# A change to a kernel

A Trainium2 kernel in Tile. Each change is traced through the code before it is run; then its result is given, and at the end why.

## The inputs

From the reference program:

~~~python
D_MODEL = 2048
BATCH = 1
SEQ = 512
DEPTH = 1
N_META = 16
CONV_K = 4
GDN_HEADS = 8
GDN_DK = 128
GDN_DV = 128
GDN_CHUNK = 64
GLA_HEADS = 4
GLA_DK = 128
GLA_DV = 256
GLA_CHUNK = 16
GLA_GATE_RANK = 16
GLA_GATE_NORMALIZER = 16.0
GDN_QK = GDN_HEADS * GDN_DK
GDN_V = GDN_HEADS * GDN_DV
GLA_QK = GLA_HEADS * GLA_DK
GLA_V = GLA_HEADS * GLA_DV
MIX_WIDTH = GDN_V + GLA_V
D_FF = -(-8 * D_MODEL // (3 * 256)) * 256
IN_SPLITS = (2 * GDN_QK + GDN_V, GDN_V, GDN_HEADS, GDN_HEADS, GLA_QK, GLA_QK, GLA_V, GLA_V, GLA_GATE_RANK)
D_IN = sum(IN_SPLITS)
IN_OFFSETS = tuple(int(i) for i in np.cumsum(IN_SPLITS)[:-1])
NORM_EPS = 1e-6
kernel_name = "hybrid_gdn_gla_meta_block"
_first_inputs = setup_inputs
_narrow_inputs = setup_inputs
~~~

The reference program's inputs, by name, type and shape:

~~~text
x: float32 [1, 512, 2048]
meta_tokens: float32 [16, 2048]
attn_norm_w: float32 [1, 2048]
w_in: float32 [1, 2048, 7200]
gdn_conv_w: float32 [1, 4, 3072]
gdn_a_log: float32 [1, 8]
gdn_dt_bias: float32 [1, 8]
gdn_norm_w: float32 [1, 128]
gla_gate_w2: float32 [1, 16, 512]
gla_gate_b: float32 [1, 512]
gla_norm_w: float32 [1, 256]
w_out: float32 [1, 2048, 2048]
ffn_norm_w: float32 [1, 2048]
w_gate: float32 [1, 2048, 5632]
w_up: float32 [1, 2048, 5632]
w_down: float32 [1, 5632, 2048]
final_norm_w: float32 [2048]
~~~

## The kernel

This version passes the check below. Parts that the changes do not touch are left out, as marked.

~~~python
import math
from contextlib import ExitStack
import concourse.bass as bass
import concourse.tile as tile
from concourse import mybir
from concourse.masks import make_identity
from concourse._compat import with_exitstack
F32 = mybir.dt.float32
F32R = mybir.dt.float32r
I32 = mybir.dt.int32
AF = mybir.ActivationFunctionType
ALU = mybir.AluOpType
AX = mybir.AxisListType.X
PSUM = bass.MemoryType.PSUM
DRAM = bass.MemoryType.DRAM
P = 128
D = 2048
KT = D // P
NM = 16
T = 512
NT = T // P
L = NM + T
HL = L // 2
DFF = 5632
EPS = 1e-6
GH, DK = 8, 128
LH = 4
O_Q, O_K, O_V, O_Z, O_A = 0, 1024, 2048, 3072, 4096
O_LQ, O_LK, O_LV, O_LR, O_LO = 4112, 4624, 5136, 6160, 7184
NCH = 5
AR = 21
TB = 11
RAW = 2
WB = 3
DMA_NS = (500, 3500)
SEM_NS = 140
WARM = 9
ORDER = "q0 k0 a0 v0 q1 k1 v1 q2 k2 v2 q3 k3 v3 Q0 V0 V1 Q1 V2 V3 z0 z1 z2 z3 R0 R1 R2 R3"
ZC = 1
EAGER = 1
LATE = 3
SPARE = 2
LIM = 6500
SP_CONV = 2
SP_GLA = 2
SQ = 1
SG = 1
INV = 2
PTB = 8
UB = 3
N2S = 22
KBLK = (12, 12, 10, 6, 4)
CS = [NM] + [P] * 4
CO = [0] + [NM + P * i for i in range(4)]
class Clock:
    now = 0.0
    last = None
    dma = 0.0
    chain = 0.0
class Paced:
    def __init__(self, eng, clock, fixed, rate):
        self.eng, self.clock, self.fixed, self.rate = eng, clock, fixed, rate
        self.end = 0.0
    def __getattr__(self, name):
        f, ck = getattr(self.eng, name), self.clock
        def issue(*args, **kw):
            out = kw.get("out", args[0] if args else None)
            if name == "dma_start":
                ck.dma = max(ck.dma + DMA_NS[0], ck.chain + DMA_NS[1])
            elif self.rate is None:
                n = math.prod(out.shape[1:])
                if name == "transpose":
                    cost = max(n / 2.4 + 13, 109)
                elif kw["rhs"].dtype == F32R:
                    cost = max(n / 2.4 + 13, 109)
                else:
                    cost = 2 * max(n / 1.2 + 4, 111)
                ck.now += cost
                ck.chain = max(ck.chain, ck.now) + SEM_NS
            elif hasattr(out, "shape"):
                hop = SEM_NS - 60 if ck.last is not self else 0
                ck.last = self
                self.end = max(self.end, ck.now, ck.chain + hop) + self.fixed + math.prod(out.shape[1:]) / self.rate
                ck.chain = self.end + 60
            return f(*args, **kw)
        return issue
@with_exitstack
def tile_block(
    ctx: ExitStack, tc: tile.TileContext,
    x, meta, attn_w, w_in, conv_w, a_log, dt_bias, gdn_w, w2, gate_b, gla_w,
    w_out, ffn_w, w_gate, w_up, w_down, final_w, out,
):
    nc = tc.nc
    clock = Clock()
    V, A, G, PE, SP = (Paced(*a) for a in (
        (nc.vector, clock, 157, 0.96), (nc.scalar, clock, 210, 1.2), (nc.gpsimd, clock, 200, 0.5),
        (nc.tensor, clock, 0, None), (nc.sync, clock, 0, 1.0)))
    mm = PE.matmul
    LN_EXP = "natural_log_exp_and_others"
    def pool(stack, name, **kw):
        return stack.enter_context(tc.tile_pool(name=name, bufs=kw.pop("bufs", 1), **kw))
    const = pool(ctx, "const")
    wp = pool(ctx, "wp")
    psD = pool(ctx, "psD", bufs=4, space=PSUM)
    psM = pool(ctx, "psM", bufs=4, space=PSUM)
    dram = pool(ctx, "dram", bufs=2, space=DRAM)
    sMx, sAr, sNB, sNA = ExitStack(), ExitStack(), ExitStack(), ExitStack()
    mx = pool(sMx, "mx")
    ar = pool(sAr, "ar", bufs=AR)
    npB = pool(sNB, "npB")
    npA = pool(sNA, "npA", side="right")
    def pd(name):
        return psD.tile([P, 512], F32, name=name, tag="d")
    def pm(name):
        return psM.tile([P, 512], F32, name=name, tag="m")
    live, promised = [0], [0]
    def ta(name, w=L):
        live[0] += 1
        return ar.tile([P, 536], F32, name=name, tag="a")[:, 0:w]
    def tb(name, dt=F32):
        return mx.tile([P, 2, P], dt, name=name, tag="b", bufs=TB)
    def two(ap):
        return ap.rearrange("p (h c) -> p h c", h=2)
    def flat(ap):
        return ap.rearrange("p a b -> p (a b)")
    tasks = []
    lim = [LIM]
    def tick():
        for t in list(tasks):
            if max(V.end, A.end) > clock.now + lim[0]:
                break
            if t[1] <= clock.now:
                step(t)
        clock.chain = clock.now
    def step(t):
        clock.chain = clock.now
        clock.dma = 0.0
        t[1] = math.inf
        try:
            t[1] = (next(t[0]) or 0) + max(clock.chain, clock.dma)
        except StopIteration:
            tasks.remove(t)
    def spawn(gen):
        tasks.append([gen, 0])
    def drain():
        while tasks:
            clock.now += 500
            tick()
    def need(ok):
        stop = clock.now + 1e6
        while not ok():
            assert clock.now < stop
            clock.now += 200
            tick()
    hooks = []
    flags = set()
    def until(f):
        while f not in flags:
            yield
    def free(n):
        live[0] -= n
    def room(n, spare):
        while live[0] + n > AR - spare:
            yield
    def room_now(n):
        promised[0] -= n
        need(lambda: live[0] + n <= AR)
    held = {}
    def acquire(tag, n=1):
        while held.get(tag, 0) >= n:
            yield
        held[tag] = held.get(tag, 0) + 1
    def release(tag):
        held[tag] -= 1
    granules = []
    state = {"dma": 0, "split": 0}
    def grow(i):
        while len(granules) <= i and jobs:
            next_job()
    def fetch(i, eng=A):
        grow(i)
        while state["dma"] <= min(i, len(granules) - 1):
            g = granules[state["dma"]]
            pl, tag, n = g.get("place", (None, "raw", RAW))
            g["raw"] = (pl or wp).tile([P, g["kk"], g["cols"]], F32, name="raw", tag=tag, bufs=n)
            for ap, c in g["loads"]:
                eng.dma_start(out=g["raw"][:, :, c:c + ap.shape[-1]], in_=ap)
            state["dma"] += 1
    def split(i):
        grow(i)
        while state["split"] <= min(i, len(granules) - 1):
            fetch(state["split"])
            g = granules[state["split"]]
            state["split"] += 1
            raw = g.pop("raw")
            if "split" in g:
                g["w"] = g["split"](raw)
                continue
            last_split()
            h = wp.tile([P, g["kk"], g["cols"]], F32R, name="wh", tag="wh", bufs=WB)
            l = wp.tile([P, g["kk"], g["cols"]], F32R, name="wl", tag="wl", bufs=WB)
            A.copy(out=h, in_=raw)
            V.tensor_tensor(out=l, in0=raw, in1=h.bitcast(F32), op=ALU.subtract)
            g["w"] = (h, l)
    def run_granules(a, b):
        for i in range(a, b):
            g = granules[i]
            split(i + WB - 2)
            fetch(i + WB + RAW - 2)
            for n, u in enumerate(g["units"]):
                u(*g["w"])
                clock.chain = clock.now
                if n == (5 if hooks else 0):
                    split(i + WB - 1)
                if hooks:
                    hooks.pop(0)()
                else:
                    tick()
            split(i + WB - 1)
            g.pop("w", None)
            if g["after"]:
                g["after"]()
    A.preload_act_table_set(LN_EXP)
    ident = const.tile([P, P], F32, name="ident")
    make_identity(nc, ident)
    onesR = const.tile([P, P], F32R, name="onesR")
    ones = onesR.bitcast(F32)
    one_c = const.tile([P, 1], F32, name="one_c")
    V.memset(one_c, 1.0)
    V.tensor_copy(out=onesR, in_=one_c.to_broadcast([P, P]))
    eps_c = const.tile([P, 1], F32, name="eps_c")
    V.memset(eps_c, EPS)
    eps_q = const.tile([P, 1], F32, name="eps_q")
    V.memset(eps_q, EPS * DK)
    colA = const.tile([P, P], F32, name="colA")
    colB = const.tile([P, 8], F32, name="colB")
    rowsA, rowsB = flat(tb("rowsA"))[:, 0:P], tb("rowsB")
    rowsB = flat(rowsB)[:, 0:P]
    mt = [mx.tile([P, 4, 2, P], F32, name="nt", tag="nt", bufs=2).rearrange("p a b c -> p (a b c)") for _ in range(2)]
# ... lines 240 to 247 left out
    tri = mx.tile([P, P], F32, name="tri")
    suR = mx.tile([P, P], F32R, name="suR")
    su = suR.bitcast(F32)
    hi64 = mx.tile([P, 1], F32, name="hi64")
    rowm = mx.tile([P, NCH], F32, name="rowm")
    bd32 = mx.tile([P, P], F32, name="bd32")
    lm = {s: mx.tile([P, 64], F32, name=f"lm{s}") for s in (1, 2, 4, 8, 16, 32, 64)}
    alog_b = mx.tile([P, GH], F32, name="alog_b")
    dtb_b = mx.tile([P, GH], F32, name="dtb_b")
    z64 = mx.tile([P, 2, P], F32, name="z64")
    z128 = mx.tile([P, 2, P], F32, name="z128")
    idd = dram.tile([33, 32], F32, name="idd", tag="idd", bufs=1)
    ntms = [mx.tile([32, 2, 32], F32, name=f"ntm{i}") for i in range(2)]
    GROUPS = [(slice(32 * g, 32 * g + 32), slice(0, 32)) for g in range(3)]
    GROUPS += [(slice(96 + 2 * g, 98 + 2 * g), slice(32, 34)) for g in range(3)]
    y0 = mx.tile([102, 11, 32], F32, name="y0")
    def t_consts():
# ... lines 265 to 275 left out
        def blocks(dst, step, w):
            n, m = dst.shape[1:]
            G.affine_select(out=dst, in_=ones[:, 0:n * m].rearrange("p (n m) -> p n m", m=m),
                            pattern=[[-step, n], [0, m]], compare_op=ALU.is_ge, fill=0.0, base=0, channel_multiplier=1)
            G.affine_select(out=dst, in_=dst, pattern=[[step, n], [0, m]], compare_op=ALU.is_ge, fill=0.0,
                            base=w - 1, channel_multiplier=-1)
# ... lines 282 to 301 left out
        V.tensor_copy(out=colB, in_=cps[:, 0:8])
        flags.add("consts")
    def rstd_of(dst, ssq, n):
        A.activation(out=dst, in_=ssq, func=AF.Ln, bias=eps_c[0:ssq.shape[0]], scale=1.0 / n)
        A.activation(out=dst, in_=dst, func=AF.Exp, scale=-0.5)
    def row_bcast(*jobs):
        for _, cols, dg in jobs:
            n, t = cols.shape
            V.tensor_tensor(out=dg[0:n, 0:t * n].rearrange("p (t n) -> p t n", n=n),
                            in0=ident[0:n, None, 0:n].to_broadcast([n, t, n]),
                            in1=cols.unsqueeze(2).to_broadcast([n, t, n]), op=ALU.mult)
        yield
        for dst, cols, dg in jobs:
            n, t = cols.shape
            ps = pm("rb")
            mm(out=ps[:, 0:t * n], lhsT=ones[0:n, :], rhs=dg[0:n, 0:t * n], start=True, stop=True)
            V.tensor_copy(out=dst, in_=ps[:, 0:t * n])
    nA = [npA.tile([P, 8, L], F32R, name=f"nA{i}") for i in range(2)]
    nB = [npB.tile([P, 8, L], F32R, name=f"nB{i}") for i in range(2)]
    def nk(k):
        return [(nA if k < 8 else nB)[i][:, k % 8, :] for i in range(2)]
    R1 = const.tile([P, L], F32, name="R1")
    xv = x.rearrange("b (t p) d -> p (b t) d", p=P)
    ssq = const.tile([P, NT, 4], F32, name="ssq")
    ssm4 = const.tile([NM, 4], F32, name="ssm4")
    ssm = const.tile([NM, 1], F32, name="ssm")
    rs4 = const.tile([P, NT], F32, name="rs4")
    xq = [[ta(f"x{g}_{t}", 512) for t in range(NT)] for g in range(4)]
    def load_x(g):
        for t in range(NT):
            SP.dma_start(out=xq[g][t], in_=xv[:, t, 512 * g:512 * g + 512])
    def n_meta():
        mps = pm("mps")
        for k in range(KT):
            PE.transpose(out=mps[:, NM * k:NM * k + NM], in_=mt[k // 8][0:NM, P * (k % 8):P * (k % 8) + P],
                         identity=ident[0:NM, 0:NM])
        mtmp = flat(tb("mtmp")).rearrange("p (k c) -> p k c", c=NM)
        V.tensor_tensor(out=mtmp, in0=mps[:, 0:256].rearrange("p (k c) -> p k c", c=NM),
                        in1=aw.unsqueeze(2).to_broadcast([P, KT, NM]), op=ALU.mult)
        for i, n in enumerate((nA, nB)):
            A.copy(out=n[0][:, :, 0:NM], in_=mtmp[:, 8 * i:8 * i + 8, :])
            V.tensor_tensor(out=n[1][:, :, 0:NM], in0=mtmp[:, 8 * i:8 * i + 8, :],
                            in1=n[0][:, :, 0:NM].bitcast(F32), op=ALU.subtract)
    n_done = [0]
    def n_tile(k):
        ps = pm("xT")
        for t in range(NT):
            PE.transpose(out=ps[:, P * t:P * t + P], in_=xq[k // 4][t][:, P * (k % 4):P * (k % 4) + P],
                         identity=ident)
        h, l = nk(k)
        A.activation(out=h[:, NM:L], in_=ps, func=AF.Copy, scale=aw[:, k:k + 1])
        V.scalar_tensor_tensor(out=l[:, NM:L], in0=ps, scalar=aw[:, k:k + 1], in1=h[:, NM:L].bitcast(F32),
                               op0=ALU.mult, op1=ALU.subtract)
        n_done[0] = k + 1
    def junk():
        return mx.tile([P, L], F32, name="sg1", tag="sg1", bufs=SG)[:, 0:512]
    def x_sq(g, t):
        A.activation(out=junk(), in_=xq[g][t], func=AF.Square, accum_out=ssq[:, t, g:g + 1])
    def m_sq(g):
        A.activation(out=junk()[0:NM], in_=mt[g // 2][0:NM, 512 * (g % 2):512 * (g % 2) + 512], func=AF.Square,
                     accum_out=ssm4[:, g:g + 1])
    def t_norm():
        V.tensor_reduce(out=rs4, in_=ssq, axis=AX, op=ALU.add)
        V.tensor_reduce(out=ssm, in_=ssm4, axis=AX, op=ALU.add)
        rstd_of(rs4, rs4, D)
        rstd_of(ssm, ssm, D)
        yield
        yield from row_bcast((R1[:, 0:NM], ssm, mx.tile([P, L], F32, name="dg", tag="sg1", bufs=SG)),
                             (R1[:, NM:L], rs4, mx.tile([P, L], F32, name="dg", tag="sq", bufs=SQ)))
        flags.add("R1")
    w_in_v = w_in[0].rearrange("(k p) c -> p k c", p=P)
    def job(loads, evac, full=True, cols=256, mw=P, kk=4, after=None, mid=None, begin=None, hv=None):
# ... lines 374 to 376 left out
        def unit(ct, k, i):
            def f(wh, wl):
# ... lines 379 to 389 left out
                if k == KT - 1:
                    need(lambda: "R1" in flags)
                    for hi, (a, b) in enumerate(hv):
                        evac(ct, bank[ct][hi][0:mw, 0:b - a], a, b)
# ... lines 394 to 399 left out
    def r1_evac(dst):
        def ev(ct, ps, a, b):
            V.tensor_tensor(out=dst[ct][:, a:b], in0=ps, in1=R1[0:ps.shape[0], a:b], op=ALU.mult)
        return ev
    tokc = mx.tile([P, NCH, 32], F32, name="tokc")
    gT = mx.tile([P, NCH, GH], F32, name="gT")
    gTH = mx.tile([P, NCH, GH], F32R, name="gTH")
    gTL = mx.tile([P, NCH, GH], F32R, name="gTL")
    bT = mx.tile([P, NCH, GH], F32, name="bT")
    t1 = mx.tile([P, NCH, GH], F32, name="t1")
    t2 = mx.tile([P, NCH, GH], F32, name="t2")
    nea = mx.tile([P, GH], F32, name="nea")
    exg = mx.tile([P, 3, NCH, GH], F32, name="exg")
    neg_egc = mx.tile([P, NCH, GH], F32, name="neg_egc")
    abT = mx.tile([64, L], F32, name="abT")
    def ab_job():
        hv = [(0, HL), (HL, L)]
        bank = []
        def split_ab(raw):
            w = wp.tile([P, 8, 64], F32R, name="wab", tag="wh", bufs=WB)
            A.copy(out=w[:, :, 0:32], in_=raw)
            V.tensor_tensor(out=w[:, :, 32:64], in0=raw, in1=w[:, :, 0:32].bitcast(F32), op=ALU.subtract)
            return (w,)
        def unit(k):
            def f(w):
                if k == 0:
                    bank.extend(pd("dn") for _ in hv)
                n_h, n_l = nk(k)
                for rows, mov, first in ((32, n_l, False), (64, n_h, False)) if k else ((64, n_h, True), (32, n_l, False)):
                    for ps, (a, b) in zip(bank, hv):
                        mm(out=ps[0:rows, 0:HL], lhsT=w[:, k % 8, 0:rows], rhs=mov[:, a:b], start=first,
                           stop=(k == KT - 1 and rows == 64))
                if k == KT - 1:
                    for ps, (a, b) in zip(bank, hv):
                        V.tensor_tensor(out=abT[:, a:b], in0=ps[0:64, 0:HL], in1=R1[0:64, a:b], op=ALU.mult)
                    spawn(t_ab())
            return f
# ... lines 437 to 440 left out
    def t_ab():
# ... lines 442 to 473 left out
        V.tensor_scalar(out=neg_egc, in0=exg[:, 0], scalar1=-1.0, scalar2=None, op0=ALU.mult)
        flags.add("ab")
    OM = [None] * 16
    mixd = dram.tile([KT, P, T], F32, name="mixd", tag="mixd", bufs=1)
    def t_silu(t, w):
        yield from acquire("sg1", SG)
        sg = mx.tile([P, L], F32, name="sg1", tag="sg1", bufs=SG)[:, 0:w]
# ... lines 481 to 491 left out
    def squares(t, w):
        sH = mx.tile([P, L], F32R, name="sqH", tag="sqH", bufs=SQ)[:, 0:w]
        sL = mx.tile([P, L], F32R, name="sqL", tag="sqL", bufs=SQ)[:, 0:w]
        sq = mx.tile([P, L], F32, name="sq", tag="sq", bufs=SQ)[:, 0:w]
        A.activation(out=sq, in_=t, func=AF.Square)
        A.copy(out=sH, in_=sq)
        yield
        V.tensor_tensor(out=sL, in0=sq, in1=sH.bitcast(F32), op=ALU.subtract)
        return sq, (sH, sL)
    pres = {}
    def gdn_job(j, gi):
        def begin():
            room_now(2)
            pres[j, gi] = [ta("pre", L + 3) for _ in range(2)]
            for p_ in pres[j, gi]:
                G.memset(p_[:, 0:3], 0.0)
        def ev(ct, ps, a, b):
            V.tensor_tensor(out=pres[j, gi][ct][:, 3 + a:3 + b], in0=ps, in1=R1[:, a:b], op=ALU.mult)
        hv = ((NM - 4, 270), (270, L)) if gi == 0 else None
        job([((O_Q, O_K, O_V)[gi] + 256 * j, 256, 0)], ev, begin=begin, hv=hv,
            after=lambda: flags.add(("pre", j, gi)))
    def t_conv(j, gi, h, res):
        t = 8 * gi + 2 * j + h
# ... lines 515 to 529 left out
        if gi < 2:
# ... lines 531 to 547 left out
            release("sq")
        flags.add(("conv", j, gi, h))
    def blk(ap, odd):
        return ap.rearrange("p h (a b c) -> p h a b c", a=2, b=2)[:, :, :, odd, :]
    def t_pair(j):
# ... lines 553 to 557 left out
        for gi in range(2):
            for h in range(2):
                yield from until(("conv", j, gi, h))
        flags.add(("qk", j))
        yield from until("ab")
        dn = dram.tile([38, 32, 32], F32, name="dn", tag="dn")
        dy = dram.tile([34, 33, 32], F32, name="dy", tag="dy")
        yield from acquire("nt", 2)
        nt = mx.tile([P, 4, 2, P], F32, name="nt", tag="nt", bufs=2)
        ntm = ntms[j % 2]
        PTs = []
        def decays(c):
            n = CS[c]
            g2 = []
            for gx in (gTH, gTL):
                t = tb("g2", F32R)
                G.tensor_tensor(out=t[0:n, :, 0:n], in0=tri[0:n, None, 0:n].to_broadcast([n, 2, n]),
                                in1=gx[0:n, c, hs:hs + 2].bitcast(F32).unsqueeze(2).to_broadcast([n, 2, n]),
                                op=ALU.mult)
                g2.append(t)
            return g2
        g2 = decays(0)
        yield
        for c in range(NCH):
# ... lines 582 to 613 left out
            if c > 0:
                pt = mx.tile([P, 2, P], F32, name="pt", tag="pt", bufs=PTB)
# ... lines 616 to 623 left out
            yield
        flags.add(("decays", j))
        for b in range(4):
            SP.dma_start(out=dn[8 * b:8 * b + 8].rearrange("x s c -> s x c"),
                         in_=nt[32 * b:32 * b + 32, :, :, 32 * b:32 * b + 32].rearrange("p c h x -> p (c h) x"))
        yield from acquire("inv")
        bl = mx.tile([102, 32, 32], F32, name="bl", tag="bl")
        y = mx.tile([102, 11, 32], F32, name="y", tag="y")
        tmp = mx.tile([102, 128], F32, name="tmp", tag="tmp")
# ... lines 633 to 645 left out
        yield
        flags.add(("inv", j))
        if j > 0:
            yield from until(("scan", j - 1))
# ... lines 650 to 652 left out
        yc = mx.tile([P, 8, 32], F32, name="yc", tag="yc")
        xc = mx.tile([P, 8, 32], F32, name="xc", tag="xc")
        ym = mx.tile([32, 2, 32], F32, name="ym", tag="ym")
# ... lines 656 to 661 left out
        S = mx.tile([P, 2, P], F32, name="S", tag="S")
        ready = {}
        def prepare(c):
            n, o = CS[c], CO[c]
            if c > 0:
                i = c - 1
                yx = mx.tile([P, 2, 320], F32, name="yx", tag="yx", bufs=2)
# ... lines 669 to 709 left out
        def scan(c):
            n, o = CS[c], CO[c]
            kt, vt, ys = ready.pop(c)
            r = vt
            if c > 0:
# ... lines 715 to 748 left out
        def t_prepare():
            for h in range(2):
                yield from until(("conv", j, 2, h))
            for c in range(NCH):
                if c > 1:
                    yield from until(("scanned", j, c - 2))
                yield from prepare(c)
                yield
                if c == NCH - 1:
                    free(2)
                flags.add(("prepared", j, c))
        spawn(t_prepare())
        for c in range(NCH):
            yield from until(("prepared", j, c))
            yield from scan(c)
            flags.add(("scanned", j, c))
            if c > 0:
                release("pt")
            yield
        flags.add(("scan", j))
        free(2)
        OM[hs:hs + 2] = [t[:, NM:L] for t in q]
# ... lines 771 to 774 left out
    def t_norm_o(tiles):
        ps = None
        for i, t in enumerate(tiles):
            yield from acquire("sq", SQ)
            rs, pair = yield from squares(t, T)
            yield
            if i == 0:
                ps = pm("on")
            for pi, sq in enumerate(pair):
                mm(out=ps, lhsT=onesR, rhs=sq, start=(i == 0 and pi == 0), stop=(i == len(tiles) - 1 and pi == 1))
            if i < len(tiles) - 1:
                release("sq")
        rstd_of(rs, ps, P * len(tiles))
        yield
        for t in tiles:
            V.tensor_tensor(out=t, in0=t, in1=rs, op=ALU.mult)
        release("sq")
        yield
    zss = {}
    def gate_job(base, j, **kw):
        def begin():
            room_now(2)
            zss[base, j] = [ta("zt", T) for _ in range(2)]
        def ev(ct, ps, a, b):
            V.tensor_tensor(out=zss[base, j][ct], in0=ps, in1=R1[:, a:b], op=ALU.mult)
        kw.setdefault("after", lambda: flags.add(("z", base, j)))
        job([((O_Z if base == 0 else O_LR) + 256 * j, 256, 0)], ev, full=False, begin=begin, **kw)
    def t_gate(base, j):
        yield from until(("z", base, j))
        zs = zss.pop((base, j))
        for z in zs:
            yield from t_silu(z, T)
        for i in range(2):
            om = OM[base + 2 * j + i]
            V.scalar_tensor_tensor(out=om, in0=om, scalar=gdnw if base == 0 else colB[:, 1 + i:2 + i], in1=zs[i],
                                   op0=ALU.mult, op1=ALU.mult)
            SP.dma_start(out=mixd[base + 2 * j + i], in_=om)
            yield
        free(4)
        flags.add(("mix", base, j))
    lqk, lvs = {}, {}
    def gla_qk_job(j):
        def beginq():
            room_now(4)
            lqk[j] = [ta("lq", T) for _ in range(2)], [ta("lk") for _ in range(2)]
        def evq(ct, ps, a, b):
            V.scalar_tensor_tensor(out=lqk[j][0][ct], in0=ps, scalar=float(DK) ** -0.5, in1=R1[:, a:b],
                                   op0=ALU.mult, op1=ALU.mult)
        def evk(ct, ps, a, b):
            V.tensor_tensor(out=lqk[j][1][ct][:, a:b], in0=ps, in1=R1[:, a:b], op=ALU.mult)
        job([(O_LQ + 256 * j, 256, 0)], evq, full=False, begin=beginq)
        job([(O_LK + 256 * j, 256, 0)], evk, after=lambda: flags.add(("lk", j)))
    def gla_v_job(h):
        def begin():
            room_now(2)
            lvs[h] = [ta("lv") for _ in range(2)]
        def ev(ct, ps, a, b):
            V.tensor_tensor(out=lvs[h][ct][:, a:b], in0=ps, in1=R1[:, a:b], op=ALU.mult)
        job([(O_LV + 256 * h, 256, 0)], ev, begin=begin, after=lambda: flags.add(("lv", h)))
    def t_gla(h):
        yield from until(("lk", h // 2))
        if h > 0:
            yield from until(("levels", h - 1))
        q, k = (t[h % 2] for t in lqk[h // 2])
        gb = colB[:, 3 + h:4 + h]
        w2h = flat(tb("w2h"))[0:48, 0:DK]
        V.memset(w2h, 0.0)
        for o in (0, 32):
            SP.dma_start(out=w2h[o:o + NM], in_=w2[0, :, DK * h:DK * h + DK])
        yield
        yield from room(4, SP_GLA)
        F, Gx = ta("F"), ta("Gx")
        e = ta("le")
        G.memset(Gx, 0.0)
        for a, b in ((0, HL), (HL, L)):
            ps = pm("lg")
            mm(out=ps[:, 0:HL], lhsT=w2h, rhs=abT[0:48, a:b], start=True, stop=True)
            A.activation(out=e[:, a:b], in_=ps[:, 0:HL], func=AF.Abs, bias=gb)
            V.tensor_scalar(out=F[:, a:b], in0=ps[:, 0:HL], scalar1=gb, scalar2=0.0, op0=ALU.add, op1=ALU.min)
            yield
        A.activation(out=e, in_=e, func=AF.Exp, scale=-1.0)
        A.activation(out=e, in_=e, func=AF.Ln, bias=one_c)
        yield
        V.tensor_tensor(out=F, in0=F, in1=e, op=ALU.subtract)
        free(1)
        sc = ta("sc", T)
        scv = sc.rearrange("p (c x) -> p c x", x=P)
        kx = k[:, NM:L]
        ps = pm("sc")
        for c in range(4):
            mm(out=ps[:, P * c:P * c + P], lhsT=kx[:, P * c:P * c + P], rhs=q[:, P * c:P * c + P],
               start=True, stop=True)
        V.tensor_tensor(out=scv, in0=ps.rearrange("p (c x) -> p c x", x=P),
                        in1=ident[:, None, :].to_broadcast([P, 4, P]), op=ALU.mult)
        yield from acquire("nt", 2)
        kst = mx.tile([P, 4, 2, P], F32, name="nt", tag="nt", bufs=2).rearrange("p a b c -> p (a b c)")
        kss = [kst[:, 0:T], kst[:, T:2 * T]]
        G.memset(kst, 0.0)
        s = 1
        while s <= 64:
            lo = 0 if s <= 8 else NM
            bv = lambda ap, s=s: ap.rearrange("p (n two s) -> p n two s", two=2, s=s)
            cv = lambda ap, s=s: ap.rearrange("p (n s) -> p n s", s=s)
            Fx, Gxx = bv(F[:, NM:L]), bv(Gx[:, NM:L])
            ks = kss[0]
            kss = kss[::-1]
            qe, ke = flat(tb("qe")), flat(tb("ke")) if s > 1 else None
            A.activation(out=cv(qe), in_=Fx[:, :, 1, :], func=AF.Exp, scale=1.0 / 16.0)
            if s > 1:
                A.activation(out=cv(ke), in_=Gxx[:, :, 0, :], func=AF.Exp, scale=1.0 / 16.0)
            V.tensor_tensor(out=cv(qe), in0=bv(q)[:, :, 1, :], in1=cv(qe), op=ALU.mult)
            if s > 1:
                V.tensor_tensor(out=bv(ks)[:, :, 0, :], in0=bv(kx)[:, :, 0, :], in1=cv(ke), op=ALU.mult)
            scored = clock.chain
            Fa, Ga = bv(F[:, lo:L]), bv(Gx[:, lo:L])
            nb = (L - lo) // (2 * s)
            G.tensor_tensor(out=Ga[:, :, 0, :], in0=Ga[:, :, 0, :],
                            in1=Fa[:, :, 1, s - 1:s].to_broadcast([P, nb, s]), op=ALU.add)
            G.tensor_tensor(out=Fa[:, :, 1, :], in0=Fa[:, :, 1, :],
                            in1=Fa[:, :, 0, s - 1:s].to_broadcast([P, nb, s]), op=ALU.add)
            summed, clock.chain = clock.chain, scored
            yield
            ps = pm("sc")
            for c in range(4):
                mm(out=ps[:, 64 * c:64 * c + 64], lhsT=(kx if s == 1 else ks)[:, P * c:P * c + P],
                   rhs=qe[:, 64 * c:64 * c + 64], start=True, stop=True)
            V.copy_predicated(scv.rearrange("p c (n two s) -> p c n two s", two=2, s=s)[:, :, :, 1, :],
                              cv(lm[s])[:, None, :, :].to_broadcast([P, 4, 64 // s, s]).bitcast(I32),
                              ps[:, 0:256].rearrange("p (c n s) -> p c n s", c=4, s=s))
            s *= 2
            clock.chain = max(clock.now, summed)
            yield
        tot = mx.tile([P, 4], F32, name="tot", tag="tot", bufs=2)
        A.activation(out=tot, in_=F[:, NM + P - 1:L:P], func=AF.Exp, scale=1.0 / 16.0)
        A.activation(out=Gx, in_=Gx, func=AF.Exp, scale=1.0 / 16.0)
        A.activation(out=F[:, NM:L], in_=F[:, NM:L], func=AF.Exp, scale=1.0 / 16.0)
        V.tensor_tensor(out=k, in0=k, in1=Gx, op=ALU.mult)
        V.tensor_tensor(out=q, in0=q, in1=F[:, NM:L], op=ALU.mult)
        yield
        release("nt")
        free(2)
        flags.add(("levels", h))
        yield from until(("lv", h))
        v = lvs.pop(h)
        om = q, k[:, NM:L]
        OM[8 + 2 * h], OM[9 + 2 * h] = om
        tok = {}
        def by_token(c):
            n, o = CS[c], CO[c]
            pt = pm("lT")
            for i, t in enumerate((k, v[0], v[1])):
                PE.transpose(out=pt[0:n, P * i:P * i + P], in_=t[:, o:o + n], identity=ident)
            kt, vf = flat(tb("lkt")), flat(tb("lvt"))
            A.copy(out=kt[0:n, 0:P], in_=pt[0:n, 0:P])
            A.copy(out=vf[0:n], in_=pt[0:n, P:3 * P])
            tok[c] = kt, vf
        S = flat(tb("lS"))
        by_token(0)
        yield
        for c in range(NCH):
            n, o = CS[c], CO[c]
            kt, vf = tok.pop(c)
            if c > 0:
                po = pm("lo")
                for i in range(2):
                    mm(out=po[:, P * i:P * i + P], lhsT=S[:, P * i:P * i + P], rhs=q[:, o - NM:o - NM + P],
                       start=True, stop=False)
                    mm(out=po[:, P * i:P * i + P], lhsT=vf[:, P * i:P * i + P], rhs=sc[:, o - NM:o - NM + P],
                       start=False, stop=True)
            if c < NCH - 1:
                pu = pm("lu")
                mm(out=pu[:, 0:256], lhsT=kt[0:n, 0:P], rhs=vf[0:n], start=True, stop=True)
                if c == 0:
                    V.tensor_copy(out=S, in_=pu[:, 0:256])
                else:
                    V.scalar_tensor_tensor(out=S, in0=S, scalar=tot[:, c - 1:c], in1=pu[:, 0:256],
                                           op0=ALU.mult, op1=ALU.add)
                by_token(c + 1)
            if c > 0:
                for i in range(2):
                    A.copy(out=om[i][:, o - NM:o - NM + P], in_=po[:, P * i:P * i + P])
            yield
        free(3)
        yield from t_norm_o(om)
        spawn(t_gate(8, h))
    sMA, sH, sMB = ExitStack(), ExitStack(), ExitStack()
    mH, mL = [None] * KT, [None] * KT
    def mix_tile(k, pl, stage):
        h, l = (pl.tile([P, T], F32R, name=f"m{q}{k}") for q in "HL")
        SP.dma_start(out=stage, in_=mixd[k])
        def f():
            A.copy(out=h, in_=stage)
            V.tensor_tensor(out=l, in0=stage, in1=h.bitcast(F32), op=ALU.subtract)
            mH[k], mL[k] = h, l
        return f
    def mix_tiles(ks, pl, stage, done):
        pend = []
        ks = list(ks)
        while ks or pend:
            while ks and len(pend) < 3:
                k = ks.pop(0)
                pend.append((mix_tile(k, pl, stage()), clock.now + DMA_NS[1]))
                clock.dma = 0.0
            f, t = pend.pop(0)
            while clock.now < t:
                yield
            f()
            done()
            yield
    def low_done():
        sNA.close()
        mixA = hbox["mixA"] = pool(sMA, "mixA", side="right")
        def stage():
            return ta("mst", T)
        def t_mixA():
            yield from room(3, 0)
            yield from mix_tiles(range(8), mixA, stage, lambda: free(1))
        spawn(t_mixA())
    jobs = ORDER.split()
    tiles = dict(q=2, k=2, v=2, a=0, Q=4, V=2, z=2, R=2)
    def next_job():
        gates = [o for o in jobs if o[0] in "zR"]
        ready = [o for o in gates if (("scanned", int(o[1]), ZC) if o[0] == "z" else ("levels", int(o[1]))) in flags]
        others = [o for o in jobs if o[0] not in "zR"]
        if ready and len(ready) >= (EAGER if len(others) > LATE else 9):
            o = ready[0]
        elif others and (not ready or live[0] + promised[0] + tiles[others[0][0]] <= AR - SPARE):
            o = others[0]
        else:
            o = (ready or gates)[0]
        jobs.remove(o)
        promised[0] += tiles[o[0]]
        j = int(o[1])
        if o[0] in "qkv":
            gdn_job(j, "qkv".index(o[0]))
        elif o[0] == "a":
            ab_job()
        elif o[0] == "Q":
            gla_qk_job(j)
        elif o[0] == "V":
            gla_v_job(j)
        else:
            gate_job(0 if o[0] == "z" else 8, j, **(dict() if jobs else dict(mid=low_done)))
        if not jobs:
            state["in"] = len(granules)
            granules.extend(rest)
    w_out_v = w_out[0].rearrange("(k p) c -> p k c", p=P)
    hbox = {}
    def tok_major(banks, wv, kbase, ktot, cb, pairs, done, new, used=lambda k: None):
        for g in range(ktot // 2):
            def unit(t, i, g=g):
                def f(wh, wl):
                    k = 2 * g + i
                    if k == 0:
                        banks[t] = new()
                    ts = slice(P * t, P * t + P)
                    need(lambda: pairs(k))
                    hi, lo = pairs(k)
                    for pi, (lhs, mov) in enumerate(((hi, wh), (lo, wh), (hi, wl))):
                        mm(out=banks[t], lhsT=lhs[:, ts], rhs=mov[:, i, :],
                           start=(k == 0 and pi == 0), stop=(k == ktot - 1 and pi == 2))
                    if t == NT - 1:
                        used(k)
                    if k == ktot - 1:
                        done(t, cb, banks[t])
                return f
            granules.append(dict(
                loads=[(wv[:, kbase + 2 * g:kbase + 2 * g + 2, 512 * cb:512 * cb + 512], 0)], kk=2, cols=512,
                units=[unit(t, i) for t in range(NT) for i in range(2)], after=None))
    places = []
    def place():
        pl, tag = places.pop(0)
        return pl.tile([P, T], F32R, name="pl", tag=tag), (pl, tag)
    def t_places(n):
        while len(places) < n:
            yield
    def wo_used(k):
        places.extend([(mix_pool(k), f"m{q}{k}") for q in "HL"])
    ssh = const.tile([P, NT, 4], F32, name="ssh")
    s1c = const.tile([P, NT], F32, name="s1c")
    r2c = const.tile([P, NT], F32, name="r2c")
    R2 = R1[:, 0:T]
    hd = dram.tile([P, NT, D], F32, name="hd", tag="hd", bufs=1)
    def junk2():
        return hbox["st"].tile([P, T], F32, name="jk", tag="jk", bufs=3)
    def wo_done(t, cb, ps):
        need(lambda: ("h", cb) in flags)
        hv = hbox["h"][cb][t]
        V.tensor_tensor(out=hv, in0=hv, in1=ps, op=ALU.add)
        A.activation(out=junk2(), in_=hv, func=AF.Square, accum_out=ssh[:, t, cb:cb + 1])
    def t_h(cb):
        h = hbox["h"][cb] = [hbox["hq"].tile([P, T], F32, name="h", tag=f"h{cb % 2}{t}") for t in range(NT)]
        for t in range(NT):
            A.dma_start(out=h[t], in_=xv[:, t, T * cb:T * cb + T])
            if t % 2:
                yield
        flags.add(("h", cb))
    B = [None] * (KT // 2)
    def t_scale():
        s = s1c
        rstd_of(s, ssh[:, :, 0], T)
        dg = hbox["dg"] = hbox["up"].tile([P, NT, P], F32, name="dgs", tag="dgs")
        V.tensor_tensor(out=dg, in0=ident[:, None, :].to_broadcast([P, NT, P]),
                        in1=s.unsqueeze(2).to_broadcast([P, NT, P]), op=ALU.mult)
        yield
    def norm_steps():
        V.tensor_reduce(out=r2c, in_=ssh, axis=AX, op=ALU.add)
        V.reciprocal(out=s1c, in_=s1c)
        rstd_of(r2c, r2c, D)
        yield
        dg = junk2()
        V.tensor_tensor(out=r2c, in0=r2c, in1=s1c, op=ALU.mult)
        V.tensor_tensor(out=dg.rearrange("p (t n) -> p t n", n=P), in0=ident[:, None, :].to_broadcast([P, NT, P]),
                        in1=r2c.unsqueeze(2).to_broadcast([P, NT, P]), op=ALU.mult)
        ps = pm("rb")
        mm(out=ps, lhsT=ones, rhs=dg, start=True, stop=True)
        yield
        V.tensor_copy(out=R2, in_=ps)
        flags.add("R2")
        yield
    def t_n2(cb):
        h = hbox["h"][cb]
        yield from acquire("n2")
        yield
        if cb == 0:
            yield from t_scale()
        for j in (2 * cb, 2 * cb + 1):
            bt = hbox["up"].tile([P, 4, 256], F32, name="bt", tag="t4", bufs=2)
            for i in range(2):
                k = 2 * j + i
                ps = pm("hT")
                c = 128 * (k % 4)
                for t in range(NT):
                    mm(out=ps[:, P * t:P * t + P], lhsT=h[t][:, c:c + P], rhs=hbox["dg"][:, t, :], start=True, stop=True)
                A.activation(out=bt[:, 2 * i:2 * i + 2, :], in_=ps, func=AF.Copy, scale=fw[:, k:k + 1])
            b12, b11, b22, b21 = (bt[:, i, :] for i in range(4))
            if j == KT // 2 - 2:
                norm = norm_steps()
                next(norm)
            elif j == KT // 2 - 1:
                next(norm)
                flags.add("hT")
            yield
            if j == KT // 2 - 1:
                next(norm)
            rt = hbox["up"].tile([P, 4, 256], F32, name="rt", tag="t4", bufs=2)
            q, r1, r2, r3 = (rt[:, i, :] for i in range(4))
            yield from t_places(7)
            pl = [place() for _ in range(7)]
            tiles_ = dict(zip(("b11", "b21", "b22", "q", "r1", "r2", "r3"), zip(pl, (b11, b21, b22, q, r1, r2, r3))))
            def high(*names):
                for n in names:
                    (p_, _), src = tiles_[n]
                    A.copy(out=p_[:, 0:256], in_=src)
            def low(*names):
                for n in names:
                    (p_, _), src = tiles_[n]
                    V.tensor_tensor(out=p_[:, 256:512], in0=src, in1=p_[:, 0:256].bitcast(F32), op=ALU.subtract)
            high("b11", "b21", "b22")
            V.tensor_tensor(out=r1, in0=b11, in1=b12, op=ALU.subtract)
            V.scalar_tensor_tensor(out=r3, in0=b22, scalar=-1.0, in1=b12, op0=ALU.mult, op1=ALU.subtract)
            V.tensor_tensor(out=r2, in0=b22, in1=r1, op=ALU.subtract)
            high("r1", "r3", "r2")
            low("b11")
            V.tensor_tensor(out=q, in0=b21, in1=r2, op=ALU.subtract)
            high("q")
            low("b21", "b22", "r1", "r3", "r2", "q")
            clock.chain = max(V.end, A.end)
            yield
            B[j] = pl
        for t in range(NT):
            SP.dma_start(out=hd[:, t, T * cb:T * cb + T], in_=h[t])
        if cb >= 2:
            places.extend((hbox["hq"], f"h{cb % 2}{t}") for t in range(NT))
        release("n2")
        if cb < 2:
            yield from t_h(cb + 2)
    for cb in range(4):
        tok_major({}, w_out_v, 0, KT, cb, lambda k: mH[k] and (mH[k], mL[k]), wo_done, lambda: pd("wo"),
                  wo_used if cb == 3 else lambda k: None)
    n_wo = len(granules)
    w_gate_v = w_gate[0].rearrange("(k p) c -> p k c", p=P)
    w_up_v = w_up[0].rearrange("(k p) c -> p k c", p=P)
    w_dn_v = w_down[0].rearrange("(k p) c -> p k c", p=P)
    KD = DFF // P
    NU = DFF // 128
    actd = dram.tile([KD, P, T], F32, name="actd", tag="actd", bufs=1)
    late = []
    def between():
        clock.chain = clock.now
        if late:
            late.pop(0)()
            clock.chain = clock.now
    def last_split():
        f = hbox.pop("split", None)
        if f:
            f()
    def split_up(raw):
        r = raw.rearrange("p (j q) (m c) -> p j (q m) c", q=2, m=2)
        a21, a11, a22, a12 = (r[:, :, i, :] for i in range(4))
        up = hbox["up"]
        ah = up.tile([P, 2, 3, P], F32R, name="ah", tag="ah", bufs=UB)
        al = up.tile([P, 2, 3, P], F32R, name="al", tag="al", bufs=UB)
        sh = wp.tile([P, 2, 4, P], F32R, name="sh", tag="wh", bufs=WB)
        sl = wp.tile([P, 2, 4, P], F32R, name="sl", tag="wl", bufs=WB)
        s = up.tile([P, 2, 4, P], F32, name="us", tag="us", bufs=2)
# ... lines 1181 to 1193 left out
        def low():
            V.tensor_tensor(out=al, in0=r[:, :, 1:4, :], in1=ah.bitcast(F32), op=ALU.subtract)
            clock.chain = clock.now
            V.tensor_tensor(out=sl, in0=s, in1=sh.bitcast(F32), op=ALU.subtract)
# ... lines 1198 to 1200 left out
    PRODUCTS = (((5, 5), (2, 1)), ((3, 6), (4, 4)), ((1, 3), (6, 2)), ((0, 0),))
    sgs = {}
    def up_block(n):
        banks = []
        wv, c0 = (w_gate_v, w_up_v)[n % 2], 256 * (n // 2)
        def evac():
            def two_(ps):
                return ps.rearrange("p (a b) -> p a b", a=2)
            if n % 2 == 0:
                need(lambda: "R2" in flags)
                sgs[0] = hbox["up"].tile([P, 4, 256], F32, name="sg", tag="t4", bufs=2)
            cu = sgs[0] if n % 2 == 0 else hbox["up"].tile([P, 4, 256], F32, name="up", tag="t4", bufs=2)
            p1 = hbox["up"].tile([P, 1, 256], F32, name="p1", tag="p1")
# ... lines 1214 to 1224 left out
            if n % 2 == 0:
                V.tensor_tensor(out=cu, in0=cu, in1=R2.unsqueeze(1).to_broadcast([P, 2, T]), op=ALU.mult)
                A.activation(out=cu, in_=cu, func=AF.Silu)
                if n == NU - 2:
# ... lines 1229 to 1233 left out
        def at_end():
            steps = evac()
            late.extend([lambda: next(steps)] * 5)
        for g in range(4):
            def unit(i, b, g=g):
                def f(w):
                    j = 2 * g + i
                    if j == 0:
                        if n == 1 and b == 0:
                            need(lambda: "hT" in flags)
                        banks.append((pd if n % 2 == 0 else pm)("ub"))
                    need(lambda: B[j])
# ... lines 1246 to 1264 left out
    ssf = const.tile([P, NT, 4], F32, name="ssf")
    rf = const.tile([P, NT], F32, name="rf")
# ... lines 1267 to 1269 left out
    def dn_done(t, cb, ps):
        need(lambda: ("hf", cb) in flags)
        hv = hbox["hf"][:, t, 512 * cb:512 * cb + 512]
        V.scalar_tensor_tensor(out=hv, in0=ps, scalar=r2c[:, t:t + 1], in1=hv, op0=ALU.mult, op1=ALU.add)
    def dn_last(t, cb, ps):
# ... lines 1275 to 1283 left out
        if cb == 3:
            for c, eng in ((0, V), (1, A), (2, V), (3, A)):
                hv = h[:, t, 512 * c:512 * c + 512]
                if eng is V:
                    V.tensor_scalar(out=hv, in0=hv, scalar1=r, scalar2=None, op0=ALU.mult)
                else:
                    A.activation(out=hv, in_=hv, func=AF.Copy, scale=r)
                SP.dma_start(out=ov[:, t, 512 * c:512 * c + 512], in_=hv)
    def t_stream(what):
        pend = []
        what = list(what)
        def load(eng):
            src, dst, key = what.pop(0)
            raw = junk2()
            eng.dma_start(out=raw, in_=src)
            pend.append((raw, dst, key, clock.now + DMA_NS[1]))
            clock.dma = 0.0
        for _ in range(3):
            load(SP)
        yield from until("up")
        while what or pend:
            while what and len(pend) < 3:
                load(A)
            raw, dst, key, t = pend.pop(0)
            while clock.now < t:
                yield
# ... lines 1310 to 1316 left out
    LK = kb[-2]
    for k0, k1 in zip(kb[:-2], kb[1:-1]):
        def used(k, k0=k0):
            places.extend(acts[k0 + k][2:])
        for cb in range(4):
            tok_major({}, w_dn_v, k0, k1 - k0, cb, lambda k, k0=k0: (k0 + k in acts) and acts[k0 + k][0:2], dn_done,
                      lambda: pd("dwn"), used if cb == 3 else lambda k: None)
    def run_last():
        for t in range(NT):
            ts = slice(P * t, P * t + P)
            for cb in range(4):
                ps = pm("dwn")
                for k in range(LK, KD):
                    wh, wl = lw[k, cb][0:2]
                    hi, lo = acts[k][0:2]
                    for pi, (lhs, mov) in enumerate(((hi, wh), (lo, wh), (hi, wl))):
                        mm(out=ps, lhsT=lhs[:, ts], rhs=mov, start=(k == LK and pi == 0),
                           stop=(k == KD - 1 and pi == 2))
                dn_last(t, cb, ps)
    rest = granules[:]
    granules.clear()
    with tc.manual_schedule():
# ... lines 1339 to 1345 left out
        ones_w = mx.tile([P, L], F32R, name="ones_w", tag="sqH", bufs=SQ)[:, 0:512]
# ... lines 1347 to 1361 left out
        for k in range(4, KT):
            hooks.append(lambda k=k: n_tile(k))
            hooks.append(lambda n=2 if k < 12 else 1: [squares_left.pop(0)() for _ in range(n) if squares_left])
        def start():
            while squares_left:
                squares_left.pop(0)()
            free(16)
            for t in [t_norm(), t_consts()] + [t_pair(j) for j in range(4)]:
                spawn(t)
            tick()
# ... lines 1372 to 1394 left out
        def t_mixB():
            yield from mix_tiles(range(8, KT), mixB, junk2, lambda: None)
            yield from t_h(0)
            yield 5000
            yield from t_h(1)
# ... lines 1400 to 1409 left out
        run_granules(n_in + n_up - 4, n_in + n_up - 2)
        flags.add("up")
        run_granules(n_in + n_up - 2, n_in + n_up)
        while late:
            late.pop(0)()
        sU.close()
        lim[0] = LIM
        dp = pool(sH, "dp")
        h = hbox["hf"] = dp.tile([P, NT, D], F32, name="hf")
        fwb = hbox["fwb"] = dp.tile([P, D], F32, name="fwb")
        def load_h(cb, eng):
            for t in range(NT):
                eng.dma_start(out=h[:, t, 512 * cb:512 * cb + 512], in_=hd[:, t, 512 * cb:512 * cb + 512])
            flags.add(("hf", cb))
        def t_hf():
            load_h(0, SP)
            while len(acts) < KBLK[0]:
                yield
            for cb in range(1, 4):
                load_h(cb, A)
                yield 5000
            A.dma_start(out=fwb, in_=final_w.partition_broadcast(P))
# ... lines 1432 to 1437 left out
_INS = ['x', 'meta_tokens', 'attn_norm_w', 'w_in', 'gdn_conv_w', 'gdn_a_log', 'gdn_dt_bias', 'gdn_norm_w',
        'gla_gate_w2', 'gla_gate_b', 'gla_norm_w', 'w_out', 'ffn_norm_w', 'w_gate', 'w_up', 'w_down',
        'final_norm_w']
_OUTS = [((1, T, D), 'float32')]
def kernel(**inputs):
# ... lines 1443 to 1449 left out
    for name in _INS:
        a = _np.ascontiguousarray(inputs[name])
        arrays[f"in_{name}_dram"] = a
        args.append(nc.dram_tensor(f"in_{name}_dram", a.shape, _mybir.dt.from_np(a.dtype), kind="ExternalInput").ap())
    for i, (shape, dtype) in enumerate(_OUTS):
        dt = _mybir.dt.from_np(_np.dtype(dtype))
        args.append(nc.dram_tensor(f"out_{i}_dram", shape, dt, kind="ExternalOutput").ap())
# ... lines 1457 to 1462 left out
~~~

## The check

Each version is built for the chip and then run in the instruction-level simulator with its race detector on. The run must end, and the outputs must be finite and agree with the reference within bounds. A version can fail by a data race, a semaphore race, a deadlock, NaN or inf, wrong values, a read of memory that it has not written, or a refusal by the build. The simulator fills memory that was never written with NaN and refuses most reads of bytes that still belong to an earlier tile. Tile gives a tile its slot at its first write; tiles of one tag take their slots in the order in which the code first writes them, while other ready work may be reordered; a deadlock over slots is found when the kernel is built.

## Change 1, to the kernel above

~~~diff
--- before.py
+++ after.py
@@ -35,7 +35,7 @@
 DMA_NS = (500, 3500)
 SEM_NS = 140
 WARM = 9
-ORDER = "q0 k0 a0 v0 q1 k1 v1 q2 k2 v2 q3 k3 v3 Q0 V0 V1 Q1 V2 V3 z0 z1 z2 z3 R0 R1 R2 R3"
+ORDER = "q0 k0 a0 v0 q1 k1 v1 Q0 q2 k2 v2 V0 V1 q3 k3 v3 Q1 V2 V3 z0 z1 z2 z3 R0 R1 R2 R3"
 ZC = 1
 EAGER = 1
 LATE = 3
~~~

### Trace

1. The diff has one hunk. `ORDER` moves `Q0` from after `v3` to after `v1`, and moves `V0 V1` from before `Q1` to between `v2` and `q3`. No shape, index or bank expression changes. What moves is the time at which tag "a" (AR = 21), tag "b" (TB = 11), tag "nt" (2) and the PSUM tags "d" and "m" are claimed by the GLA tasks relative to the GDN pairs.

2. Is the set of jobs intact? The new string holds q, k, v for 0..3, a0, Q0, Q1, V0..V3, z0..z3 and R0..R3, which is 28 entries, as before. `tiles` has a key for each letter. The last job is still a gate, because gates are taken early only when ready or when no others remain. `mid=low_done` therefore still reaches a gate job. This closes.

3. Do producers still precede consumers? `t_gla` starts with `until(("lk", h // 2))`, and its matmul reads `abT`. `a0` is third in the order and `Q0` is now eighth. `ab_job` writes `abT` at k == KT - 1 in its own unit, which is emitted before any unit of Q0. `lm` and `colB` come from `t_consts`, spawned in `start`, many jobs earlier; `ones` and `ident` are made in the setup code before it. v is popped only after `("lv", h)`. No read moves ahead of its write.

4. Tag "a" counts, first trips. Pair 0 holds 6 and pair 1 holds 6, so 12. Q0 calls `room_now(4)`, giving 16. q2 gives 18 and k2 gives 20. v2 needs 22 > 21, so `need` ticks until something is freed. Can pair 0 free without a later PE job? It needs "ab", its own convs and its own scan. `t_prepare` does `free(2)` and the scan end does `free(2)`, so live falls to 16 and v2 makes 18. The old order met the same block one job later in count: three pairs made 18, q3 20, k3 22.

5. Can a conv be stuck at 20 live tiles? Lines of `t_conv` are left out, so its claim on `SP_CONV` is not visible. Pairs 0 and 1 have all their pre tiles by live = 12, and during Q0 the count is 16, which leaves three below 19. A pair-2 conv that waits at 20 is released by pair 0's four tiles, and pair 0 does not depend on pair 2.

6. Middle trip. With OM0 2, pair 1 6, pair 2 6 and Q0 4, live is 18. V0 makes 20. Pair 1's scan then frees 4, leaving 16. While more than LATE = 3 others remain, any ready gate is taken first. So z0 and z1 enter before q3 once `("scanned", j, 1)` is set, each taking 2 and freeing 4.

7. Can GLA 0 starve? `room(4, SP_GLA)` needs live <= 15. After z0 and z1 with pair 2 scanned, the holders are OM2 2, Q0 4, V0 2 and V1 2, so 10, and pair 3 brings 16. Pair 3 frees 4, giving 12. GLA 0 runs there at the latest. Even with Q1 added first, 20 falls to 16 after pair 3. z2 is then ready, and the gate is selected once `live[0] + promised[0] + tiles` is above 19. The wait likely has an exit.

8. Last trips. With V2, V3 and the R gates left, each R gate needs `("levels", h)` unless no others remain. Beyond `("lk", h // 2)` and the levels of the head before, levels wait only for room and "nt". "nt" is released at the end of the levels without a wait on a PE job in between. No circular hold shows.

9. Tag "b". `w2h` is written before the `room` yield, so it now occupies one slot for longer while pairs 1 and 2 run decays and scans. Does that exhaust 11? The chunk loop of GLA 0 keeps S, kt and vf (3) over a yield, and GLA 1 keeps qe (1); its ke is last read before the yield. Decays keep g2 (2, and possibly 2 more). `prepare` and `scan` are partly left out, so their share cannot be formed. `t_prepare` stays at most two chunks ahead by `until(("scanned", j, c - 2))`. The printed lines show no twelfth live tile, but this is the thinnest margin.

10. PSUM. `pm` tiles inside `t_gla` are written and evacuated between two yields; `pd` is used only by jobs. In the GLA and pair tasks, the one `pm` tile held over yields is "on" in `t_norm_o`. Its later squares pass `acquire("sq", SQ)`, whose holder releases it on its own progress. Four slots cover it.

11. Weighing: data edges are unchanged, since Tile orders every access by the emitted order. The only exposure is a slot hold. Tag "a" has an exit in each case counted, with v2 at 20 of 21 the riskiest, closed by pair 0's `free(2)` calls. The residual risk is tag "b" exhaustion, which would be a deadlock at build. The forecast is a pass with moderate doubt.

Verdict before the run: it passes the check (chance of passing: 60 in 100).

### Result

The version produced NaN or inf.

~~~text
NonfiniteError: mixd_162 has 65536 nan elements, 100%
~~~

## Trying a fix

The message reports 65536 NaNs in `mixd`, 100 per cent of what was examined. That is P * T = 128 * 512, exactly one slice `mixd[k]`, so a stage load very likely read a slice before its store. `t_gate` issues that store and then sets `("mix", base, j)`. The last input job runs `low_done` as `mid`, which spawns `t_mixA`; that task waits only for `room(3, 0)` and loads `mixd[0]` to `mixd[7]`. Room says nothing about the four GDN gates. The new `ORDER` puts `q3 k3 v3` behind `Q0 V0 V1`, so pair 3's scan, norm and gate end nearer to, or after, `low_done`. Which slice failed is not printed. A repair must make the loads follow the stores in the emitted order. The existing flags supply this; waiting before `room` keeps its count fresh. On the printed lines, `t_mixB` has the same unguarded read, so it gets its own waits.

~~~diff
--- before.py
+++ after.py
@@ -988,4 +988,6 @@
             return ta("mst", T)
         def t_mixA():
+            for j in range(4):
+                yield from until(("mix", 0, j))
             yield from room(3, 0)
             yield from mix_tiles(range(8), mixA, stage, lambda: free(1))
@@ -1394,4 +1396,6 @@
         places.extend((n2p, f"n{i}") for i in range(N2S))
         def t_mixB():
+            for j in range(4):
+                yield from until(("mix", 8, j))
             yield from mix_tiles(range(8, KT), mixB, junk2, lambda: None)
             yield from t_h(0)
~~~

Each flag is set after both stores of its gate are emitted, so every load of `mixd` now follows its store and Tile orders the pair. The gates need no tile of `mixA`, so the wait has an exit, and `t_mixA` claims its three stages later, when fewer tiles are live. The risk is a left-out line that closes a pool without draining tasks, or a tag "b" or tag "a" fault of the patched version. Chance of passing: 80 in 100.

The patched version passed the check.

The pass confirms that the missing wait was the fault; it does not tell which slab was read early or which hunk was needed, and the patched version was not run on a chip. The lines before `t_mixB` are left out, so it is not shown that its loads were unguarded; no printed line orders them after the stores. The patch cures the fault with more order than needed: `mixd[0]` now waits for all four GDN gates. A wait on the flag of each slab's own gate, before `mix_tile` is called for that slab, would order less. The forecast's "when fewer tiles are live" was not shown.

## Why change 1 failed

Tile takes dependencies from the emitted order, so a load of `mixd[k]` that is emitted first gets no edge from the store that comes later. This rule rests on how Tile works and on the code. On the printed lines, nothing but the modelled clock put the stores first before the change. A chip would be harmed too: the load would bring stale DRAM bytes into the `w_out` matmuls.

The trace in hindsight. Step 3 went wrong. It checked `abT`, the constants and v, then closed with "No read moves ahead of its write" for the whole kernel. No step visited `mixd`, and step 11 repeated the claim as "data edges are unchanged, since Tile orders every access by the emitted order". The edit changes that emitted order itself, so step 11's "The only exposure is a slot hold" is false too.

Step 2 stopped at `low_done` still reaching a gate job and did not ask what `t_mixA` waits for. A search for the flag `("mix", base, j)` finds it set in `t_gate` and awaited on no printed line of the failing version. Also, `(ready or gates)[0]` can emit a gate job whose scan or levels are unfinished, so being the last job proves nothing about the stores. The exact trigger depends on the modelled clock.

Step 2 also miscounts: both strings hold 27 entries (12 + 1 + 2 + 4 + 4 + 4), not 28, though the set of jobs is indeed unchanged. Steps 4 to 10 looked for slot holds, and the patched version passed with the whole new `ORDER` in place, so none of them was a deadlock.

To carry over. When a change reorders jobs among cooperatively run tasks, list every tensor or tile, in DRAM or on chip, that one task writes and another reads, and check that the code forces the write to be emitted before the read, for example by a wait on the writer's flag. A flag that is set but awaited nowhere marks an order that may be kept only by timing.
